# A change to a kernel

A Trainium2 kernel in Tile for eight cores. Each change is traced through the code before it is run; then its result is given, and at the end why.

## The inputs

From the reference program:

~~~python
D_MODEL = 2048
BATCH = 1
SEQ = 512
DEPTH = 1
MLSTM_HEADS = 4
MLSTM_HEAD_DIM = 256
D_MLSTM = MLSTM_HEADS * MLSTM_HEAD_DIM
CHUNK = 128
FOURIER_GROUPS = 4
FOURIER_GROUP_DIM = 256
D_FOURIER = FOURIER_GROUPS * FOURIER_GROUP_DIM
N_BRANCHES = 2
N_EXPERTS = 16
CAPACITY_FACTOR = 2
D_EXPERT = 1024
EPS = 1e-6
N_GATE_COLS = 4 * MLSTM_HEADS
N_IN = 4 * D_MLSTM + D_FOURIER + N_GATE_COLS + N_BRANCHES * D_MODEL
kernel_name = "hybrid_mlstm_fnet_ec_moe_encoder"
_drawn_inputs = setup_float32
def setup_float32(seed: int = 0) -> dict:
    key = jax.random.key(0)
    ks = jax.random.split(key, 16)
    f32 = jnp.float32
    nrm = lambda k, shape, fan_in: jax.random.normal(k, shape, f32) * (fan_in ** -0.5)
    x = jax.random.normal(ks[0], (BATCH, SEQ, D_MODEL), f32)
    norm1_g = 1.0 + 0.02 * jax.random.normal(ks[1], (DEPTH, D_MODEL), f32)
    w_in = nrm(ks[2], (DEPTH, D_MODEL, N_IN), D_MODEL)
    b_i = 0.1 * jax.random.normal(ks[3], (DEPTH, 2, MLSTM_HEADS), f32)
    b_f = 3.0 + 3.0 * jax.random.uniform(ks[4], (DEPTH, 2, MLSTM_HEADS), f32)
    b_if = jnp.stack([b_i[:, 0], b_f[:, 0], b_i[:, 1], b_f[:, 1]], axis=1)
    mh_g = 1.0 + 0.02 * jax.random.normal(ks[5], (DEPTH, D_MLSTM), f32)
    w_a = nrm(ks[6], (DEPTH, D_MLSTM, D_MODEL), D_MLSTM)
    w_b = nrm(ks[7], (DEPTH, D_FOURIER, D_MODEL), D_FOURIER)
    w_out = nrm(ks[8], (DEPTH, D_MODEL, D_MODEL), D_MODEL)
    norm2_g = 1.0 + 0.02 * jax.random.normal(ks[9], (DEPTH, D_MODEL), f32)
    w_router = nrm(ks[10], (DEPTH, D_MODEL, N_EXPERTS), D_MODEL)
    w1 = nrm(ks[11], (DEPTH, N_EXPERTS, D_MODEL, D_EXPERT), D_MODEL)
    w3 = nrm(ks[12], (DEPTH, N_EXPERTS, D_MODEL, D_EXPERT), D_MODEL)
    w2 = nrm(ks[13], (DEPTH, N_EXPERTS, D_EXPERT, D_MODEL), D_EXPERT)
    final_g = 1.0 + 0.02 * jax.random.normal(ks[14], (D_MODEL,), f32)
    return {"x": x, "norm1_g": norm1_g, "w_in": w_in, "b_if": b_if, "mh_g": mh_g,
            "w_a": w_a, "w_b": w_b, "w_out": w_out, "norm2_g": norm2_g,
            "w_router": w_router, "w1": w1, "w3": w3, "w2": w2, "final_g": final_g}
def setup_float32(seed=0):
    import zlib
    import numpy as np
    out = dict(_drawn_inputs(seed))
    spreads = {}
    factors = {'mh_g': 7.095, 'norm2_g': 4.323, 'final_g': 2.786}
    for name, (base, spread) in spreads.items():
        noise = np.random.default_rng([zlib.crc32(name.encode()), seed]).standard_normal(out[name].shape)
        drawn = base * np.exp(spread * noise) if base else spread * noise
        out[name] = __import__('jax').numpy.asarray(drawn.astype(out[name].dtype))
    for name, factor in factors.items():
        out[name] = (out[name] * factor).astype(out[name].dtype)
    return out
def setup_inputs():
    return {k: jnp.asarray(v).astype(jnp.bfloat16) for k, v in setup_float32(0).items()}
~~~

## The kernel

This version passes the check below. Parts that the changes do not touch are left out, as marked.

~~~python
import numpy as np
import concourse.bass as bass
import concourse.tile as tile
from concourse import mybir
from concourse.libnrt import PhysicalAddress
from concourse.replica_groups import get_dma_mask_from_physical, logical_to_physical_core_id
BF = mybir.dt.bfloat16
F16 = mybir.dt.float16
F32 = mybir.dt.float32
I32 = mybir.dt.int32
ALU = mybir.AluOpType
ACT = mybir.ActivationFunctionType
AX = mybir.AxisListType
GROUPS = [list(range(8))]
ALL = ("core_a", "core_b", "hbm")
EPS = 1e-6
NSLOT = 17
def input_shard_spec():
    return {
        "w_a": (None, None, ALL),
        "w_b": (None, None, ALL),
        "w_out": (None, None, ALL),
        "w_router": (None, ALL, None),
        "norm2_g": (None, ALL),
        "final_g": (ALL,),
        "w1": (None, ALL, None, None),
        "w3": (None, ALL, None, None),
        "w2": (None, ALL, None, None),
    }
def _consts():
    c = {}
    t = np.arange(512)
    ph = 2 * np.pi * ((t[:, None] * t[None, :]) % 512) / 512
    cs = np.stack([np.cos(ph), -np.sin(ph)], 0) / np.sqrt(512)
    c["cs"] = cs.reshape(2, 4, 128, 512).transpose(2, 0, 1, 3).reshape(128, 4096).astype(np.float16)
    s = np.arange(128)
    tri = (s[None, :] >= s[:, None]).astype(np.float16)
    c["tri"] = np.concatenate([tri, tri.T], 1)
    pk = np.zeros((128, 128 + 64 + 4), np.float32)
    pk[:, :128] = np.eye(128)
    pk[:, 128:192] = np.arange(64)[None, :]
    pk[:, 192:196] = np.arange(4)[None, :] * 128 + s[:, None]
    c["pk"] = pk
    code = np.zeros((128, 4, 2), np.int32)
    for i in range(4):
        code[:, i, :] = (511 - (i * 128 + s))[:, None]
# ... lines 47 to 61 left out
    return c
def _peer(arm, r):
    phys = logical_to_physical_core_id(arm.logical - arm.logical % 8 + r, arm.node_id_4)
    pa = PhysicalAddress.from_phys(phys, arm.node_id_4)
    return dict(pid=pa.pnc, routing_id=pa.rid, dma_engine_mask=get_dma_mask_from_physical(arm.pa.phys, phys))
def kernel(tc, ins, outs):
# ... lines 68 to 71 left out
    C = {k: nc.inline_tensor(v, name="cst_" + k) for k, v in _consts().items()}
    out = outs[0]
    PE, V, S, P = nc.tensor, nc.vector, nc.scalar, nc.gpsimd
    POOL = mybir.EngineType.Pool
    from contextlib import ExitStack
    with ExitStack() as es:
        sl = es.enter_context(tc.sbuf_pool(name="sl", bufs=1))
        sb = es.enter_context(tc.sbuf_pool(name="sb", bufs=1))
        wk = es.enter_context(tc.sbuf_pool(name="wk", bufs=2))
        ps = es.enter_context(tc.psum_pool(name="ps", bufs=8))
        p1 = p2 = sb
        def bank(shape=(128, 512), dt=F32):
            return ps.tile(list(shape), dt, tag="b", name="bk")
        def slot(i, shape, dt, name):
            return sl.tile(list(shape), dt, tag=f"s{i}", name=name)
        LD = nc.sync.dma_start
        x_in = ins["x"][0, :, :].rearrange("(i p) d -> p i d", p=128)
        win = ins["w_in"][0, :, :].rearrange("(k p) c -> p k c", p=128)
        x01 = [slot(h, [128, 2, 2048], BF, f"x{h}") for h in range(2)]
        pk = sb.tile([128, 196], F32, name="pk")
        P.dma_start(out=pk[:], in_=C["pk"][:, :])
        g1 = sb.tile([128, 16], BF, name="g1")
        P.dma_start(out=g1[:], in_=ins["norm1_g"][0, :].rearrange("(k p) -> p k", p=128))
        for i in range(4):
            LD(out=x01[i // 2][:, i % 2, :], in_=x_in[:, i, :])
        wuc = slot(5, [128, 16, 144], BF, "wuc")
        wkv = slot(4, [128, 16, 256], BF, "wkv")
        def halves(dst, src, n=2):
            w = dst.shape[1] // n
            for h in range(n):
                LD(out=dst[:, h * w : (h + 1) * w, :], in_=src[:, h * w : (h + 1) * w, :])
        halves(wkv[:], win[:, :, bass.ds(par * 1024 + hd * 256 + 1024, 256)])
        LD(out=wuc[:, :, 128:144], in_=win[:, :, 5120:5136])
        halves(wuc[:, :, 0:128], win[:, :, bass.ds(pid * 128 + 4096, 128)])
        pc = sb.tile([128, 784], F16, name="pc")
        LD(out=pc[:], in_=C["pc"][bass.ds(pid, 1), :, :].rearrange("o p c -> (o p) c"))
        bif = sb.tile([128, 16], BF, name="bif")
        LD(out=bif[:], in_=ins["b_if"][0, :, :].rearrange("g h -> (g h)").unsqueeze(0).to_broadcast([128, 16]))
        tri = sb.tile([128, 1024], F16, tag="tri", name="tri")
        V.memset(tri[:, 128:896], 1.0)
        LD(out=tri[:, 0:128], in_=C["tri"][:, 0:128])
        LD(out=tri[:, 896:1024], in_=C["tri"][:, 128:256])
        def wcols(i, name, src):
            t = slot(i, [128, src.shape[1], src.shape[2]], BF, name)
            halves(t[:], src)
            return t
        wq = wcols(6, "wq", win[:, :, bass.ds(hd * 256, 256)])
        wo = wcols(7, "wo", win[:, :, bass.ds(hd * 256 + 3072, 256)])
        mhg = sb.tile([128, 256], BF, name="mhg")
        LD(out=mhg[:], in_=ins["mh_g"][0:1, bass.ds(hd * 256, 256)].to_broadcast([128, 256]))
        wgb = wcols(9, "wgb", win[:, :, bass.ds(pid * 256 + 7184, 256)])
        csn = slot(12, [128, 2, 4, 512], F16, "csn")
        LD(out=csn[:], in_=C["cs"][:, :].rearrange("p (c i j) -> p c i j", c=2, i=4))
        wga = wcols(8, "wga", win[:, :, bass.ds(pid * 256 + 5136, 256)])
        wab = slot(10, [128, 16, 256], BF, "wab")
        wbt, wat = wab[:, 0:8, :], wab[:, 8:16, :]
        LD(out=wbt, in_=ins["w_b"][0, :, :].rearrange("(k p) c -> p k c", p=128))
        LD(out=wat, in_=ins["w_a"][0, :, :].rearrange("(k p) c -> p k c", p=128))
        wot = wcols(11, "wou", ins["w_out"][0, :, :].rearrange("(k p) c -> p k c", p=128))
        g2 = sb.tile([128, 2], BF, name="g2")
        LD(out=g2[:], in_=ins["norm2_g"][0, :].rearrange("(k p) -> p k", p=128))
        wr = sb.tile([128, 2, 16], BF, name="wr")
        LD(out=wr[:], in_=ins["w_router"][0, :, :].rearrange("(k p) e -> p k e", p=128))
        code = sb.tile([128, 4, 2], I32, name="code")
        LD(out=code[:], in_=C["code"][:, :].rearrange("p (i e) -> p i e", e=2))
        fg = sb.tile([128, 256], BF, name="fg")
        LD(out=fg[:], in_=ins["final_g"][:].unsqueeze(0).to_broadcast([128, 256]))
        EW = []
        for e in range(2):
            for cq in range(4):
                for wn in ("w1", "w3"):
                    EW.append((16, ins[wn][0, e, :, cq * 256 : (cq + 1) * 256].rearrange("(k p) c -> p k c", p=128)))
        for cq in range(4):
            for e in range(2):
                EW.append((8, ins["w2"][0, e, :, cq * 512 : (cq + 1) * 512].rearrange("(k p) c -> p k c", p=128)))
        ESLOT = [13, 14, 15, 16, 12, 7, 4, 2, 3, 8, 9, 10, 5, 1, 0, 6, 13, 14, 15, 16, 12, 7, 4, 2]
        etile = []
        def load_experts(n):
            for _ in range(n):
                j = len(etile)
                etile.append(wcols(ESLOT[j], f"ew{j}", EW[j][1]))
        eye32, iota, tok = pk[:, 0:128], pk[:, 128:192], pk[:, 192:196]
        dft = pc[:, 0:512].rearrange("p (c k) -> p c k", c=2)
        jpos, ssum = pc[:, 512:768], pc[:, 768:784]
        eyeb = sb.tile([128, 128], BF, name="eyeb")
        V.tensor_copy(eyeb[:], eye32)
        eyeh = sb.tile([128, 128], F16, name="eyeh")
        V.tensor_copy(eyeh[:], eye32)
        g1f = sb.tile([128, 16], F32, name="g1f")
        V.tensor_copy(g1f[:], g1[:])
        ST = sb.tile([128, 3, 4, 2, 33], F16, name="ST")
        P.memset(ST[:], 0.0)
        sel = sb.tile([33, 2, 128], BF, name="sel")
# ... lines 165 to 167 left out
        Mr = sb.tile([33, 512], BF, name="Mr")
        P.memset(Mr[:], 0.0)
        vaug = sb.tile([128, 4, 257], F16, tag="vaug", name="vaug")
        P.memset(vaug[:, :, 256:257], 1.0)
        sqv = sb.tile([128, 1], BF, name="sqv")
        P.memset(sqv[:], 0.0625)
        sqo = sb.tile([128, 16], BF, name="sqo")
        P.memset(sqo[:], 1.0)
        S.preload_act_table_set("natural_log_exp_and_others")
        hTs = [slot(2 + h, [128, 8, 512], F16, f"hT{h}") for h in range(2)]
        def hT(k, ts=slice(0, 512)):
            return hTs[k // 8][:, k % 8, ts]
        for i in range(4):
# ... lines 181 to 191 left out
        ss = sb.tile([128, 4], F32, name="ss")
# ... lines 193 to 195 left out
        lnm = sb.tile([128, 4], F32, name="lnm")
        S.activation(lnm[:], ss[:], ACT.Ln, scale=1.0 / 2048, bias=EPS)
        rstd = sb.tile([128, 4], F32, name="rstd")
        S.activation(rstd[:], lnm[:], ACT.Exp, scale=-0.5)
        rstdh = sb.tile([128, 4], F32, name="rstdh")
        V.tensor_scalar(out=rstdh[:], in0=rstd[:], scalar1=0.5, scalar2=None, op0=ALU.mult)
        xo = sb.tile([128, 4, 256], BF, name="xo")
        for h in range(2):
            P.tensor_copy(xo[:, 2 * h : 2 * h + 2, :], x01[h][:, :, bass.ds(pid * 256, 256)])
        mask = sb.tile([128, 2, 4, 256], BF, tag="m4a", name="mask")
# ... lines 206 to 208 left out
        kvu = sb.tile([128, 3, 512], F16, tag="kvu", name="kvu")
        kvb = sb.tile([128, 2, 3, 512], F16, tag="kvb", name="kvb")
# ... lines 211 to 214 left out
        bifx = sb.tile([128, 16], F32, name="bifx")
# ... lines 216 to 223 left out
        rbc = sb.tile([128, 512], F32, name="rbc")
        S.activation(rbc[:], prb[:], ACT.Copy)
        gt = sb.tile([128, 4, 16], F32, name="gt")
# ... lines 227 to 236 left out
        rbo = sb.tile([128, 256], F32, name="rbo")
        V.tensor_copy(rbo[:], rbc[:, bass.ds(par * 256, 256)])
        rso = sb.tile([128, 2], F32, name="rso")
        V.tensor_copy(rso[:], rstdh[:, bass.ds(par * 2, 2)])
        V.tensor_tensor(out=kvu[:, 2, :], in0=pu[:], in1=rbc[:], op=ALU.mult)
        with tc.collective(replica_groups=GROUPS, shared_outs=[kvb[:]], sems=1, stream="kvu") as cc:
# ... lines 243 to 245 left out
            P.tensor_copy(kvb[:, bass.ds(par, 1), :, :], kvu[:].unsqueeze(1))
            cc.wait_inc(cc.sems[0], 16, acquire=[kvb[:]])
        load_experts(4)
        qT = sb.tile([128, 2, 256], F16, name="qT")
        for m in range(2):
            pq = bank((128, 256))
            for k in range(16):
                PE.matmul(pq[:], wq[:, k, m * 128 : (m + 1) * 128], hown[:, k, :], start=k == 0, stop=k == 15)
            V.scalar_tensor_tensor(out=qT[:, m, :], in0=pq[:], scalar=1.0 / 16, in1=rbo[:], op0=ALU.mult, op1=ALU.mult)
        gsel = p1.tile([128, 4, 4, 1], F32, name="gsel")
        V.tensor_copy(gsel[:], gt[:].rearrange("p i (g h) -> p i g h", h=4)[:, :, :, bass.ds(hd, 1)])
        gs = gsel[:].rearrange("p i g o -> p i (g o)")
        z, li = gs[:, :, 1:4:2], gs[:, :, 0:4:2]
        ab = p1.tile([128, 4, 2], F32, name="ab")
        S.activation(ab[:], z, ACT.Abs)
        S.activation(ab[:], ab[:], ACT.Exp, scale=-1.0)
        S.activation(ab[:], ab[:], ACT.Ln, bias=1.0)
        mn = p1.tile([128, 4, 2], F32, name="mn")
        V.tensor_scalar(out=mn[:], in0=z, scalar1=0.0, scalar2=None, op0=ALU.min)
        nlf = p1.tile([128, 4, 2], F32, name="nlf")
        V.tensor_tensor(out=nlf[:], in0=ab[:], in1=mn[:], op=ALU.subtract)
        for kind, src, cols in ((0, nlf[:, :, 0:1], slice(0, 1)), (1, nlf[:, :, 1:2], slice(32, 33)), (2, li, slice(0, 33, 32))):
            V.tensor_copy(ST[:, kind, :, 0, cols], src)
            V.tensor_tensor(out=ST[:, kind, :, 1, cols], in0=src, in1=ST[:, kind, :, 0, cols], op=ALU.subtract)
        prow = bank((33, 512))
        n = 0
# ... lines 272 to 283 left out
        nB = p1.tile([33, 512], F32, tag="nB", name="nB")
        S.activation(nB[:], prow[:], ACT.Copy)
        arow = p1.tile([33, 512], F32, tag="arow", name="arow")
        V.tensor_tensor(out=arow[:], in0=pli[:], in1=nB[:], op=ALU.add)
        V.tensor_tensor_scan(out=Mr[0:1, :], data0=arow[0:1, :], data1=arow[0:1, :], initial=0.0, op0=ALU.max, op1=ALU.max)
        V.tensor_tensor_scan(out=Mr[32:33, ::-1], data0=arow[32:33, ::-1], data1=arow[32:33, ::-1], initial=0.0, op0=ALU.max, op1=ALU.max)
        Mo = p1.tile([33, 256], BF, name="Mo")
        V.tensor_copy(Mo[:], Mr[:, bass.ds(par * 256, 256)])
        fl = p1.tile([33, 256], F32, name="fl")
        V.tensor_tensor(out=fl[:], in0=nB[:, bass.ds(par * 256, 256)], in1=Mo[:], op=ALU.subtract)
# ... lines 294 to 298 left out
        acol = p1.tile([128, 4, 33], F32, name="acol")
        V.tensor_copy(acol[:], pac[:, 0:4, :])
        floor = p1.tile([128, 2, 33], F32, name="floor")
        S.activation(floor[:], pac[:, 4:6, :], ACT.Exp)
        mhh = sb.tile([128, 256], F32, name="mhh")
        P.tensor_scalar(out=mhh[:], in0=mhg[:], scalar1=0.5, scalar2=None, op0=ALU.mult)
        og = sb.tile([128, 2, 256], F32, tag="og", name="og")
        for m in range(2):
# ... lines 307 to 309 left out
            tho = wk.tile([128, 256], F32, tag="hh", name="tho")
            S.activation(tho[:], po[:], ACT.Tanh, scale=rso[:, m : m + 1])
            V.scalar_tensor_tensor(out=og[:, m, :], in0=tho[:], scalar=1.0, in1=mhh[:], op0=ALU.add, op1=ALU.mult)
        zs = sb.tile([128, 4, 256], F16, tag="zs", name="zs")
        for hf in range(2):
            pz = bank((128, 2, 256))
            for q in range(2):
                i = hf * 2 + q
                for c in range(2):
                    PE.matmul(pz[:, q, :], kvb[:, c, 2, i * 128 : (i + 1) * 128], dft[:, c, :], start=c == 0, stop=c == 1)
            S.activation(zs[:, hf * 2 : hf * 2 + 2, :], pz[:], ACT.Copy)
        pvt = bank((128, 4, 256), F16)
        for i in range(4):
            for c in range(2):
                PE.transpose(pvt[:, i, c * 128 : (c + 1) * 128], kvb[:, 1, c, i * 128 : (i + 1) * 128], eyeh[:])
        V.tensor_copy(vaug[:, :, 0:256], pvt[:])
        puf = bank()
        for i in range(4):
            PE.matmul(puf[:], zs[:, i, 0:128], csn[:, 0, i, :], start=i == 0, stop=False)
            PE.matmul(puf[:], zs[:, i, 128:256], csn[:, 1, i, :], start=False, stop=i == 3)
        uf = sb.tile([128, 512], F16, tag="uf", name="uf")
        V.tensor_copy(uf[:], puf[:])
        ufev = slot(6, [128, 8, 512], F16, "ufev")
        with tc.collective(replica_groups=GROUPS, shared_outs=[ufev[:]], sems=1, stream="uf") as cc:
            inc = cc.remote_dma_broadcast_einops(ufev[:], uf[:], remote_sem=cc.sems[0], repeat="R p f -> S p R f")
            cc.wait_inc(cc.sems[0], inc, acquire=[ufev[:]])
        Wt = slot(4, [128, 2, 4, 256], F32, "Wt")
        for d in range(2):
            for hf in range(2):
                pa = bank((128, 2, 256))
                for q in range(2):
                    s_ = hf * 2 + q
# ... lines 342 to 344 left out
        PT = sb.tile([128, 2, 4, 256], F16, tag="m4b", name="PT")
        for hf in range(2):
# ... lines 347 to 354 left out
        def branch_gate(b, m):
            pg = bank()
            wg = wgb if b else wga
            for k in range(16):
                PE.matmul(pg[:], wg[:, k, m * 128 : (m + 1) * 128], hT(k), start=k == 0, stop=k == 15)
            gp = wk.tile([128, 512], F32, tag="gp", name="gp")
            V.tensor_tensor(out=gp[:], in0=pg[:], in1=rbc[:], op=ALU.mult)
            S.activation(gates[:, b, m, :], gp[:], ACT.Tanh, scale=0.5)
        hmT = sb.tile([128, 2, 256], F16, name="hmT")
        hms = []
        for m in range(2):
            pn = []
            rr = []
            for d in range(2):
# ... lines 369 to 371 left out
                r_ = wk.tile([128, 1], F32, tag="r_", bufs=4, name="r_")
                V.scalar_tensor_tensor(out=r_[:], in0=pd_[:, 256:257], scalar=-1.0, in1=floor[:, m, 32 * d : 32 * d + 1], op0=ALU.mult, op1=ALU.max)
                V.tensor_tensor(out=r_[:], in0=r_[:], in1=pd_[:, 256:257], op=ALU.max)
                V.reciprocal(r_[:], r_[:])
                pn.append(pd_)
                rr.append(r_)
            hf_ = wk.tile([128, 256], F32, tag="hf_", name="hf_")
            S.activation(hf_[:], pn[0][:, 0:256], ACT.Copy, scale=rr[0][:])
            hh = wk.tile([128, 256], F32, tag="hh", name="hh")
            V.scalar_tensor_tensor(out=hh[:], in0=pn[1][:, 0:256], scalar=rr[1][:], in1=hf_[:], op0=ALU.mult, op1=ALU.add)
            sq = wk.tile([128, 1], F32, tag="sq", name="sq")
            S.activation(hf_[:], hh[:], ACT.Square, accum_out=sq[:])
            S.activation(sq[:], sq[:], ACT.Ln, scale=1.0 / 256, bias=EPS)
            S.activation(sq[:], sq[:], ACT.Exp, scale=-0.5)
            hm = wk.tile([128, 256], F16, tag="hm", name="hm")
            V.scalar_tensor_tensor(out=hm[:], in0=hh[:], scalar=sq[:], in1=og[:, m, :], op0=ALU.mult, op1=ALU.mult)
            hms.append(hm)
        branch_gate(1, 0)
        phT = bank((128, 2, 256), F16)
        for m in range(2):
            for c in range(2):
                PE.transpose(phT[:, c, m * 128 : (m + 1) * 128], hms[m][:, c * 128 : (c + 1) * 128], eyeh[:])
        V.tensor_copy(hmT[:], phT[:])
        hmev = slot(1, [128, 8, 2, 256], F16, "hmev")
        with tc.collective(replica_groups=GROUPS, shared_outs=[hmev[:]], sems=1, stream="hm") as cc:
            inc = cc.remote_dma_broadcast_einops(hmev[:].rearrange("p r c t -> p r (c t)"), hmT[:].rearrange("p c t -> p (c t)"), remote_sem=cc.sems[0], repeat="R p f -> S p R f")
            cc.wait_inc(cc.sems[0], inc, acquire=[hmev[:]])
        load_experts(3)
        mg = sb.tile([128, 2, 512], F16, tag="kvu", name="mg")
        mev = [slot(0, [128, 8, 512], F16, "mev0"), None]
        for m in range(2):
# ... lines 403 to 408 left out
            yb = wk.tile([128, 512], F32, tag="yb", bufs=1, name="yb")
# ... lines 410 to 414 left out
            ya = wk.tile([128, 512], F32, tag="gp", name="ya")
# ... lines 416 to 419 left out
            with tc.collective(replica_groups=GROUPS, shared_outs=[mev[m][:]], sems=1, stream=f"m{m}") as cc:
                inc = cc.remote_dma_broadcast_einops(mev[m][:], mg[:, m, :], remote_sem=cc.sems[0], repeat="R p f -> S p R f")
                cc.wait_inc(cc.sems[0], inc, acquire=[mev[m][:]])
        load_experts(7)
        pxo = bank((128, 2, 512), BF)
        for n_ in range(2):
            for i in range(4):
                PE.transpose(pxo[:, n_, i * 128 : (i + 1) * 128], xo[:, i, n_ * 128 : (n_ + 1) * 128], eyeb[:])
        xoT = sb.tile([128, 2, 512], BF, tag="vaug", name="xoT")
        S.activation(xoT[:], pxo[:], ACT.Copy)
        g2f = sb.tile([128, 2], F32, name="g2f")
        V.tensor_copy(g2f[:], g2[:])
        x1h = sb.tile([128, 2, 512], F16, name="x1h")
        gh = sb.tile([128, 2, 512], F16, tag="og", name="gh")
        gl = sb.tile([128, 2, 512], F16, tag="tri", name="gl")
        sq1 = sb.tile([128, 2, 512], BF, tag="nB", name="sq1")
# ... lines 436 to 440 left out
        for n_ in range(2):
            x1 = wk.tile([128, 512], F32, tag="gp", name="x1")
# ... lines 443 to 448 left out
        for n_ in range(2):
            PE.matmul(plg[:], wr[:, n_, :], gh[:, n_, :], start=n_ == 0, stop=False)
            PE.matmul(plg[:], wr[:, n_, :], gl[:, n_, :], start=False, stop=n_ == 1)
        for n_ in range(2):
            PE.matmul(psq[:], sqo[:], sq1[:, n_, :], start=n_ == 0, stop=n_ == 1)
        lgm = p2.tile([16, 4, 512], F16, tag="m4a", name="lgm")
        sqm = lgm[:, 2:4, :].bitcast(BF)
        S.activation(lgm[:, 0, :], plg[:], ACT.Copy)
        S.activation(sqm[:, 0, :], psq[:], ACT.Copy)
        V.tensor_tensor(out=lgm[:, 1, :], in0=plg[:], in1=lgm[:, 0, :], op=ALU.subtract)
        V.tensor_tensor(out=sqm[:, 1, :], in0=psq[:], in1=sqm[:, 0, :], op=ALU.subtract)
        lgev = p2.tile([128, 4, 512], F16, tag="m4b", name="lgev")
        with tc.collective(replica_groups=GROUPS, shared_outs=[lgev[:]], sems=1, stream="lg") as cc:
            inc = cc.remote_dma_broadcast_einops(lgev[:].rearrange("p a f -> p (a f)"), lgm[:].rearrange("p a f -> p (a f)"), remote_sem=cc.sems[0], repeat="R p f -> S (R p) f")
            cc.wait_inc(cc.sems[0], inc, acquire=[lgev[:]])
        pxg = bank((128, 4, 256), F16)
        for i in range(4):
            for n_ in range(2):
                PE.transpose(pxg[:, i, n_ * 128 : (n_ + 1) * 128], gh[:, n_, i * 128 : (i + 1) * 128], eyeh[:])
        xgm = p2.tile([128, 4, 256], BF, tag="zs", name="xgm")
        V.tensor_copy(xgm[:], pxg[:])
        xev = [slot(0, [128, 8, 2, 256], BF, "xev0"), slot(6, [128, 8, 2, 256], BF, "xev1")]
        with tc.collective(replica_groups=GROUPS, shared_outs=[xev[0][:], xev[1][:]], sems=1, stream="xg") as cc:
            inc = 0
            for h in range(2):
                inc += cc.remote_dma_broadcast_einops(xev[h][:].rearrange("p r i d -> p r (i d)"), xgm[:, 2 * h : 2 * h + 2, :].rearrange("p i d -> p (i d)"), remote_sem=cc.sems[0], repeat="R p f -> S p R f")
            cc.wait_inc(cc.sems[0], inc, acquire=[xev[0][:], xev[1][:]])
        S.preload_act_table_set("natural_log_exp_and_others")
        pl = bank((128, 4, 32))
        sqev = lgev[:, 2:4, :].bitcast(BF)
        for i in range(4):
            ts_ = slice(i * 128, (i + 1) * 128)
            PE.matmul(pl[:, i, 16:17], sqev[:, 0, ts_], sqv[:], start=True, stop=False)
            PE.matmul(pl[:, i, 16:17], sqev[:, 1, ts_], sqv[:], start=False, stop=True)
        for i in range(4):
            ts_ = slice(i * 128, (i + 1) * 128)
            PE.matmul(pl[:, i, 0:16], lgev[:, 0, ts_], ssum, start=True, stop=False)
            PE.matmul(pl[:, i, 0:16], lgev[:, 1, ts_], ssum, start=False, stop=True)
        rs2 = p2.tile([128, 4], F32, name="rs2")
        S.activation(rs2[:], pl[:, :, 16], ACT.Ln, scale=1.0 / 2048, bias=EPS)
        S.activation(rs2[:], rs2[:], ACT.Exp, scale=-0.5)
        mx = p2.tile([128, 4], F32, name="mx")
        V.reduce_max(mx[:], pl[:, :, 0:16], axis=AX.X)
        V.scalar_tensor_tensor(out=mx[:], in0=mx[:], scalar=-1.0, in1=rs2[:], op0=ALU.mult, op1=ALU.mult)
        ex = p2.tile([128, 4, 16], F32, name="ex")
        den = p2.tile([128, 4], F32, name="den")
        for i in range(4):
            S.activation(ex[:, i, :], pl[:, i, 0:16], ACT.Exp, scale=rs2[:, i : i + 1], bias=mx[:, i : i + 1], accum_out=den[:, i : i + 1])
        V.reciprocal(den[:], den[:])
        aff = p2.tile([128, 4, 2], F32, name="aff")
        V.tensor_tensor(out=aff[:], in0=ex[:, :, 0:2], in1=den[:].unsqueeze(2).to_broadcast([128, 4, 2]), op=ALU.mult)
        key = p2.tile([128, 4, 2], F32, name="key")
        V.tensor_scalar(out=key[:], in0=aff[:], scalar1=1e-30, scalar2=None, op0=ALU.add)
        ki = key[:].bitcast(I32)
        V.tensor_scalar(out=ki, in0=ki, scalar1=-512, scalar2=None, op0=ALU.bitwise_and)
        V.tensor_tensor(out=ki, in0=ki, in1=code[:], op=ALU.bitwise_or)
        nkey = p2.tile([128, 4, 2], F32, name="nkey")
        V.tensor_scalar(out=nkey[:], in0=key[:], scalar1=-1.0, scalar2=None, op0=ALU.mult)
        rank = p2.tile([128, 4, 2], F32, name="rank")
# ... lines 508 to 511 left out
        for i in range(4):
            jk1 = wk.tile([128, 512], BF, tag="rj", bufs=2, name="jk1")
            V.tensor_scalar(out=jk1[:], in0=pbk[0][:], scalar1=key[:, i, 0:1], scalar2=0.0, op0=ALU.is_gt, op1=ALU.add, accum_out=rank[:, i, 0:1])
            jk2 = wk.tile([128, 512], BF, tag="rj2", bufs=2, name="jk2")
            S.activation(jk2[:], pbk[1][:], ACT.Sign, bias=nkey[:, i, 1:2], accum_out=rank[:, i, 1:2])
        V.tensor_scalar(out=rank[:, :, 1:2], in0=rank[:, :, 1:2], scalar1=511.0, scalar2=0.5, op0=ALU.add, op1=ALU.mult)
        Sel = p2.tile([128, 4, 128], BF, tag="nB", name="Sel")
        Gt = p2.tile([128, 4, 128], BF, tag="arow", name="Gt")
# ... lines 520 to 525 left out
        xg = p2.tile([128, 16, 128], BF, tag="kvb", name="xg")
        for g in range(4):
# ... lines 528 to 532 left out
            if g % 2 == 0:
                V.tensor_copy(xg[:, g * 4 : g * 4 + 4, :], pxe[:])
            else:
                S.activation(xg[:, g * 4 : g * 4 + 4, :], pxe[:], ACT.Copy)
        pG = bank((128, 512), BF)
        for i in range(4):
            PE.transpose(pG[:, i * 128 : (i + 1) * 128], Gt[:, i, :], eyeb[:])
        Gm = p2.tile([128, 512], BF, tag="uf", name="Gm")
        V.tensor_scalar(out=Gm[:], in0=pG[:], scalar1=0.5, scalar2=None, op0=ALU.mult)
        Gev = slot(11, [128, 8, 512], BF, "Gev")
        with tc.collective(replica_groups=GROUPS, shared_outs=[Gev[:]], sems=1, stream="G") as cc:
            inc = cc.remote_dma_broadcast_einops(Gev[:], Gm[:], remote_sem=cc.sems[0], repeat="R p f -> S p R f")
            cc.wait_inc(cc.sems[0], inc, acquire=[Gev[:]])
        load_experts(10)
        actT = p2.tile([128, 2, 8, 64], BF, tag="tri", name="actT")
        for e in range(2):
            for cq in range(4):
                w13 = etile[(e * 4 + cq) * 2 : (e * 4 + cq) * 2 + 2]
                pab = [bank((128, 2, 64)), bank((128, 2, 64))]
                for w_ in range(2):
                    for f in range(2):
                        for k in range(16):
                            PE.matmul(pab[w_][:, f, :], w13[w_][:, k, f * 128 : (f + 1) * 128], xg[:, k, e * 64 : (e + 1) * 64], start=k == 0, stop=k == 15)
                th = wk.tile([128, 2, 64], F32, tag="th", bufs=2, name="th")
                S.activation(th[:], pab[0][:], ACT.Tanh, scale=0.5)
                sa = wk.tile([128, 2, 64], F32, tag="sa", bufs=2, name="sa")
                V.scalar_tensor_tensor(out=sa[:], in0=th[:], scalar=1.0, in1=pab[0][:], op0=ALU.add, op1=ALU.mult)
                V.tensor_tensor(out=actT[:, e, cq * 2 : cq * 2 + 2, :], in0=sa[:], in1=pab[1][:], op=ALU.mult)
        ysb = p2.tile([128, 2048], BF, tag="m4a", name="ysb")
        for cq in range(4):
            w2c = etile[16 + cq * 2 : 18 + cq * 2]
            py = bank()
            for k in range(8):
# ... lines 566 to 569 left out
            else:
                S.activation(ysb[:, cq * 512 : (cq + 1) * 512], py[:], ACT.Copy)
        yev = p2.tile([128, 8, 256], BF, tag="m4b", name="yev")
        with tc.collective(replica_groups=GROUPS, shared_outs=[yev[:]], sems=1, stream="y") as cc:
            inc = cc.remote_dma_broadcast_einops(yev[:], ysb[:].rearrange("p (s f) -> p s f", s=8), remote_sem=cc.sems[0], rearrange="R p S f -> S p R f")
            cc.wait_inc(cc.sems[0], inc, acquire=[yev[:]])
        fm = p2.tile([128, 4, 129], F32, tag="og", name="fm")
        fev = [slot(8 + i, [128, 8, 129], F32, f"fev{i}") for i in range(4)]
        S.preload_act_table_set("natural_log_exp_and_others")
        for i in range(4):
            po2 = bank((128, 256))
            ts_ = slice(i * 128, (i + 1) * 128)
            for n_ in range(2):
                PE.matmul(po2[:, n_ * 128 : (n_ + 1) * 128], x1h[:, n_, ts_], eyeh[:], start=n_ == 0, stop=False)
            for r in range(8):
                PE.matmul(po2[:], Gev[:, r, ts_], yev[:, r, :], start=False, stop=r == 7)
            ssf = fm[:, i, 128:129]
            jk3 = wk.tile([128, 256], BF, tag="rj", bufs=2, name="jk3")
            S.activation(jk3[:], po2[:], ACT.Square, accum_out=ssf)
            V.tensor_tensor(out=fm[:, i, 0:128].bitcast(BF), in0=po2[:], in1=fg[:], op=ALU.mult)
            with tc.collective(replica_groups=GROUPS, shared_outs=[fev[i][:]], sems=1, stream=f"f{i}") as cc:
                inc = cc.remote_dma_broadcast_einops(fev[i][:], fm[:, i, :], remote_sem=cc.sems[0], repeat="R p f -> S p R f")
                cc.wait_inc(cc.sems[0], inc, acquire=[fev[i][:]])
        for i in range(4):
            rs3 = wk.tile([128, 1], F32, tag="rs3", bufs=4, name="rs3")
            V.reduce_sum(rs3[:], fev[i][:, :, 128:129].rearrange("p r o -> p (r o)"), axis=AX.X)
            S.activation(rs3[:], rs3[:], ACT.Ln, scale=1.0 / 2048, bias=EPS)
            S.activation(rs3[:], rs3[:], ACT.Exp, scale=-0.5)
            ob = slot((0, 1, 3, 5)[i], [128, 8, 256], BF, "ob")
            V.tensor_scalar(out=ob[:], in0=fev[i][:, :, 0:128].bitcast(BF), scalar1=rs3[:], scalar2=None, op0=ALU.mult)
            nc.sync.dma_start(out=out[0, i * 128 : (i + 1) * 128, :], in_=ob[:].rearrange("p r d -> p (r d)"))
~~~

## The check

Each version is built for the chip and then run in the instruction-level simulator with its race detector on. The run must end, and the outputs must be finite and agree with the reference within bounds. A version can fail by a data race, a semaphore race, a deadlock, NaN or inf, wrong values, a read of memory that it has not written, or a refusal by the build. The simulator fills memory that was never written with NaN and refuses most reads of bytes that still belong to an earlier tile. Tile gives a tile its slot at its first write; tiles of one tag take their slots in the order in which the code first writes them, while other ready work may be reordered; a deadlock over slots is found when the kernel is built.

## Change 1, to the kernel above

~~~diff
--- before.py
+++ after.py
@@ -14,7 +14,7 @@
 GROUPS = [list(range(8))]
 ALL = ("core_a", "core_b", "hbm")
 EPS = 1e-6
-NSLOT = 17
+DEPTH = 3
 def input_shard_spec():
     return {
         "w_a": (None, None, ALL),
@@ -31,8 +31,8 @@
     c = {}
     t = np.arange(512)
     ph = 2 * np.pi * ((t[:, None] * t[None, :]) % 512) / 512
-    cs = np.stack([np.cos(ph), -np.sin(ph)], 0) / np.sqrt(512)
-    c["cs"] = cs.reshape(2, 4, 128, 512).transpose(2, 0, 1, 3).reshape(128, 4096).astype(np.float16)
+    cs = np.stack([np.cos(ph), -np.sin(ph)], 0)[:, :128] / np.sqrt(512)
+    c["cs"] = cs.reshape(2, 128, 128, 4).transpose(1, 0, 3, 2).reshape(128, 1024).astype(np.float16)
     s = np.arange(128)
     tri = (s[None, :] >= s[:, None]).astype(np.float16)
     c["tri"] = np.concatenate([tri, tri.T], 1)
@@ -89,11 +89,12 @@
         win = ins["w_in"][0, :, :].rearrange("(k p) c -> p k c", p=128)
         x01 = [slot(h, [128, 2, 2048], BF, f"x{h}") for h in range(2)]
         pk = sb.tile([128, 196], F32, name="pk")
-        P.dma_start(out=pk[:], in_=C["pk"][:, :])
-        g1 = sb.tile([128, 16], BF, name="g1")
-        P.dma_start(out=g1[:], in_=ins["norm1_g"][0, :].rearrange("(k p) -> p k", p=128))
+        LD(out=pk[:], in_=C["pk"][:, :])
+        g1 = sb.tile([16, 128], BF, name="g1")
         for i in range(4):
             LD(out=x01[i // 2][:, i % 2, :], in_=x_in[:, i, :])
+            if i == 0:
+                LD(out=g1[:], in_=ins["norm1_g"][0, :].rearrange("(k p) -> k p", p=128))
         wuc = slot(5, [128, 16, 144], BF, "wuc")
         wkv = slot(4, [128, 16, 256], BF, "wkv")
         def halves(dst, src, n=2):
@@ -120,8 +121,8 @@
         mhg = sb.tile([128, 256], BF, name="mhg")
         LD(out=mhg[:], in_=ins["mh_g"][0:1, bass.ds(hd * 256, 256)].to_broadcast([128, 256]))
         wgb = wcols(9, "wgb", win[:, :, bass.ds(pid * 256 + 7184, 256)])
-        csn = slot(12, [128, 2, 4, 512], F16, "csn")
-        LD(out=csn[:], in_=C["cs"][:, :].rearrange("p (c i j) -> p c i j", c=2, i=4))
+        csn = sb.tile([128, 2, 4, 128], F16, name="csn")
+        LD(out=csn[:], in_=C["cs"][:, :].rearrange("p (c b a) -> p c b a", c=2, b=4))
         wga = wcols(8, "wga", win[:, :, bass.ds(pid * 256 + 5136, 256)])
         wab = slot(10, [128, 16, 256], BF, "wab")
         wbt, wat = wab[:, 0:8, :], wab[:, 8:16, :]
@@ -144,12 +145,20 @@
         for cq in range(4):
             for e in range(2):
                 EW.append((8, ins["w2"][0, e, :, cq * 512 : (cq + 1) * 512].rearrange("(k p) c -> p k c", p=128)))
-        ESLOT = [13, 14, 15, 16, 12, 7, 4, 2, 3, 8, 9, 10, 5, 1, 0, 6, 13, 14, 15, 16, 12, 7, 4, 2]
+        ESLOT = [13, 12, 14, 15, 16, 7, 4, 2, 3, 8, 9, 10, 5, 1, 11, 0, 6, 12, 14, 15, 16, 7, 4, 2]
         etile = []
+        ring = []
         def load_experts(n):
             for _ in range(n):
                 j = len(etile)
-                etile.append(wcols(ESLOT[j], f"ew{j}", EW[j][1]))
+                t = slot(ESLOT[j], [128, EW[j][0], 4096 // EW[j][0]], BF, f"ew{j}")
+                w = EW[j][0] // 2
+                for h in range(2):
+                    ld = LD(out=t[:, h * w : (h + 1) * w, :], in_=EW[j][1][:, h * w : (h + 1) * w, :])
+                    ring.append(ld.ins)
+                    if len(ring) > DEPTH:
+                        tc.add_manual_dep(ld.ins, ring[-1 - DEPTH].name, mybir.DependencyInfo(mybir.DependencyClass.Sync, mybir.DependencyReason.DATA), reason="bounded run-ahead of the weight loads")
+                etile.append(t)
         eye32, iota, tok = pk[:, 0:128], pk[:, 128:192], pk[:, 192:196]
         dft = pc[:, 0:512].rearrange("p (c k) -> p c k", c=2)
         jpos, ssum = pc[:, 512:768], pc[:, 768:784]
@@ -158,7 +167,9 @@
         eyeh = sb.tile([128, 128], F16, name="eyeh")
         V.tensor_copy(eyeh[:], eye32)
         g1f = sb.tile([128, 16], F32, name="g1f")
-        V.tensor_copy(g1f[:], g1[:])
+        pg1 = bank((128, 16), BF)
+        PE.transpose(pg1[:], g1[:], eyeb[0:16, 0:16])
+        V.tensor_copy(g1f[:], pg1[:])
         ST = sb.tile([128, 3, 4, 2, 33], F16, name="ST")
         P.memset(ST[:], 0.0)
         sel = sb.tile([33, 2, 128], BF, name="sel")
@@ -260,6 +271,7 @@
         S.activation(ab[:], z, ACT.Abs)
         S.activation(ab[:], ab[:], ACT.Exp, scale=-1.0)
         S.activation(ab[:], ab[:], ACT.Ln, bias=1.0)
+        S.preload_act_table_set("exp_and_others")
         mn = p1.tile([128, 4, 2], F32, name="mn")
         V.tensor_scalar(out=mn[:], in0=z, scalar1=0.0, scalar2=None, op0=ALU.min)
         nlf = p1.tile([128, 4, 2], F32, name="nlf")
@@ -310,25 +322,38 @@
             tho = wk.tile([128, 256], F32, tag="hh", name="tho")
             S.activation(tho[:], po[:], ACT.Tanh, scale=rso[:, m : m + 1])
             V.scalar_tensor_tensor(out=og[:, m, :], in0=tho[:], scalar=1.0, in1=mhh[:], op0=ALU.add, op1=ALU.mult)
-        zs = sb.tile([128, 4, 256], F16, tag="zs", name="zs")
+        pzs = []
         for hf in range(2):
             pz = bank((128, 2, 256))
             for q in range(2):
                 i = hf * 2 + q
                 for c in range(2):
                     PE.matmul(pz[:, q, :], kvb[:, c, 2, i * 128 : (i + 1) * 128], dft[:, c, :], start=c == 0, stop=c == 1)
-            S.activation(zs[:, hf * 2 : hf * 2 + 2, :], pz[:], ACT.Copy)
+            pzs.append(pz)
+        z1 = wk.tile([128, 2, 256], F32, tag="gp", name="z1")
+        S.activation(z1[:], pzs[1][:], ACT.Copy)
+        ac = wk.tile([128, 2, 256], F32, tag="yb", bufs=1, name="ac")
+        V.tensor_tensor(out=ac[:], in0=pzs[0][:], in1=z1[:], op=ALU.add)
+        bd = wk.tile([128, 2, 2, 128], F32, tag="gp", name="bd")
+        V.tensor_tensor(out=bd[:].rearrange("p q c d -> p q (c d)"), in0=pzs[0][:], in1=z1[:], op=ALU.subtract)
+        Y = sb.tile([128, 4, 2, 128], F16, tag="zs", name="Y")
+        for b_, op in ((0, ALU.add), (2, ALU.subtract)):
+            P.tensor_tensor(out=Y[:, b_, :, :].rearrange("p c d -> p (c d)"), in0=ac[:, 0, :], in1=ac[:, 1, :], op=op)
+        V.tensor_tensor(out=Y[:, 1, 0, :], in0=bd[:, 0, 0, :], in1=bd[:, 1, 1, :], op=ALU.subtract)
+        V.tensor_tensor(out=Y[:, 1, 1, :], in0=bd[:, 0, 1, :], in1=bd[:, 1, 0, :], op=ALU.add)
+        V.tensor_tensor(out=Y[:, 3, 0, :], in0=bd[:, 0, 0, :], in1=bd[:, 1, 1, :], op=ALU.add)
+        V.tensor_tensor(out=Y[:, 3, 1, :], in0=bd[:, 0, 1, :], in1=bd[:, 1, 0, :], op=ALU.subtract)
         pvt = bank((128, 4, 256), F16)
         for i in range(4):
             for c in range(2):
                 PE.transpose(pvt[:, i, c * 128 : (c + 1) * 128], kvb[:, 1, c, i * 128 : (i + 1) * 128], eyeh[:])
         V.tensor_copy(vaug[:, :, 0:256], pvt[:])
-        puf = bank()
-        for i in range(4):
-            PE.matmul(puf[:], zs[:, i, 0:128], csn[:, 0, i, :], start=i == 0, stop=False)
-            PE.matmul(puf[:], zs[:, i, 128:256], csn[:, 1, i, :], start=False, stop=i == 3)
+        puf = bank((128, 4, 128))
+        for b_ in (1, 3, 0, 2):
+            for c in range(2):
+                PE.matmul(puf[:, b_, :], Y[:, b_, c, :], csn[:, c, b_, :], start=c == 0, stop=c == 1)
         uf = sb.tile([128, 512], F16, tag="uf", name="uf")
-        V.tensor_copy(uf[:], puf[:])
+        V.tensor_copy(uf[:].rearrange("p (a b) -> p b a", b=4), puf[:])
         ufev = slot(6, [128, 8, 512], F16, "ufev")
         with tc.collective(replica_groups=GROUPS, shared_outs=[ufev[:]], sems=1, stream="uf") as cc:
             inc = cc.remote_dma_broadcast_einops(ufev[:], uf[:], remote_sem=cc.sems[0], repeat="R p f -> S p R f")
@@ -380,9 +405,8 @@
             hh = wk.tile([128, 256], F32, tag="hh", name="hh")
             V.scalar_tensor_tensor(out=hh[:], in0=pn[1][:, 0:256], scalar=rr[1][:], in1=hf_[:], op0=ALU.mult, op1=ALU.add)
             sq = wk.tile([128, 1], F32, tag="sq", name="sq")
-            S.activation(hf_[:], hh[:], ACT.Square, accum_out=sq[:])
-            S.activation(sq[:], sq[:], ACT.Ln, scale=1.0 / 256, bias=EPS)
-            S.activation(sq[:], sq[:], ACT.Exp, scale=-0.5)
+            S.activation(hf_[:], hh[:], ACT.Square, scale=1.0 / 16, accum_out=sq[:])
+            P.tensor_scalar(out=sq[:], in0=sq[:], scalar1=EPS, scalar2=-0.5, op0=ALU.add, op1=ALU.pow)
             hm = wk.tile([128, 256], F16, tag="hm", name="hm")
             V.scalar_tensor_tensor(out=hm[:], in0=hh[:], scalar=sq[:], in1=og[:, m, :], op0=ALU.mult, op1=ALU.mult)
             hms.append(hm)
@@ -458,22 +482,20 @@
         V.tensor_tensor(out=lgm[:, 1, :], in0=plg[:], in1=lgm[:, 0, :], op=ALU.subtract)
         V.tensor_tensor(out=sqm[:, 1, :], in0=psq[:], in1=sqm[:, 0, :], op=ALU.subtract)
         lgev = p2.tile([128, 4, 512], F16, tag="m4b", name="lgev")
-        with tc.collective(replica_groups=GROUPS, shared_outs=[lgev[:]], sems=1, stream="lg") as cc:
+        xev = [slot(0, [128, 8, 2, 256], BF, "xev0"), slot(6, [128, 8, 2, 256], BF, "xev1")]
+        xgm = p2.tile([128, 4, 256], BF, tag="zs", name="xgm")
+        with tc.collective(replica_groups=GROUPS, shared_outs=[lgev[:], xev[0][:], xev[1][:]], sems=2, stream="lg") as cc:
             inc = cc.remote_dma_broadcast_einops(lgev[:].rearrange("p a f -> p (a f)"), lgm[:].rearrange("p a f -> p (a f)"), remote_sem=cc.sems[0], repeat="R p f -> S (R p) f")
+            pxg = bank((128, 4, 256), F16)
+            for i in range(4):
+                for n_ in range(2):
+                    PE.transpose(pxg[:, i, n_ * 128 : (n_ + 1) * 128], gh[:, n_, i * 128 : (i + 1) * 128], eyeh[:])
+            V.tensor_copy(xgm[:], pxg[:])
+            inx = 0
+            for h in range(2):
+                inx += cc.remote_dma_broadcast_einops(xev[h][:].rearrange("p r i d -> p r (i d)"), xgm[:, 2 * h : 2 * h + 2, :].rearrange("p i d -> p (i d)"), remote_sem=cc.sems[1], repeat="R p f -> S p R f")
             cc.wait_inc(cc.sems[0], inc, acquire=[lgev[:]])
-        pxg = bank((128, 4, 256), F16)
-        for i in range(4):
-            for n_ in range(2):
-                PE.transpose(pxg[:, i, n_ * 128 : (n_ + 1) * 128], gh[:, n_, i * 128 : (i + 1) * 128], eyeh[:])
-        xgm = p2.tile([128, 4, 256], BF, tag="zs", name="xgm")
-        V.tensor_copy(xgm[:], pxg[:])
-        xev = [slot(0, [128, 8, 2, 256], BF, "xev0"), slot(6, [128, 8, 2, 256], BF, "xev1")]
-        with tc.collective(replica_groups=GROUPS, shared_outs=[xev[0][:], xev[1][:]], sems=1, stream="xg") as cc:
-            inc = 0
-            for h in range(2):
-                inc += cc.remote_dma_broadcast_einops(xev[h][:].rearrange("p r i d -> p r (i d)"), xgm[:, 2 * h : 2 * h + 2, :].rearrange("p i d -> p (i d)"), remote_sem=cc.sems[0], repeat="R p f -> S p R f")
-            cc.wait_inc(cc.sems[0], inc, acquire=[xev[0][:], xev[1][:]])
-        S.preload_act_table_set("natural_log_exp_and_others")
+            cc.wait_inc(cc.sems[1], inx, acquire=[xev[0][:], xev[1][:]])
         pl = bank((128, 4, 32))
         sqev = lgev[:, 2:4, :].bitcast(BF)
         for i in range(4):
@@ -485,8 +507,8 @@
             PE.matmul(pl[:, i, 0:16], lgev[:, 0, ts_], ssum, start=True, stop=False)
             PE.matmul(pl[:, i, 0:16], lgev[:, 1, ts_], ssum, start=False, stop=True)
         rs2 = p2.tile([128, 4], F32, name="rs2")
-        S.activation(rs2[:], pl[:, :, 16], ACT.Ln, scale=1.0 / 2048, bias=EPS)
-        S.activation(rs2[:], rs2[:], ACT.Exp, scale=-0.5)
+        V.tensor_scalar(out=rs2[:], in0=pl[:, :, 16], scalar1=1.0 / 2048, scalar2=EPS, op0=ALU.mult, op1=ALU.add)
+        P.tensor_scalar(out=rs2[:], in0=rs2[:], scalar1=-0.5, scalar2=None, op0=ALU.pow)
         mx = p2.tile([128, 4], F32, name="mx")
         V.reduce_max(mx[:], pl[:, :, 0:16], axis=AX.X)
         V.scalar_tensor_tensor(out=mx[:], in0=mx[:], scalar=-1.0, in1=rs2[:], op0=ALU.mult, op1=ALU.mult)
@@ -539,10 +561,6 @@
             PE.transpose(pG[:, i * 128 : (i + 1) * 128], Gt[:, i, :], eyeb[:])
         Gm = p2.tile([128, 512], BF, tag="uf", name="Gm")
         V.tensor_scalar(out=Gm[:], in0=pG[:], scalar1=0.5, scalar2=None, op0=ALU.mult)
-        Gev = slot(11, [128, 8, 512], BF, "Gev")
-        with tc.collective(replica_groups=GROUPS, shared_outs=[Gev[:]], sems=1, stream="G") as cc:
-            inc = cc.remote_dma_broadcast_einops(Gev[:], Gm[:], remote_sem=cc.sems[0], repeat="R p f -> S p R f")
-            cc.wait_inc(cc.sems[0], inc, acquire=[Gev[:]])
         load_experts(10)
         actT = p2.tile([128, 2, 8, 64], BF, tag="tri", name="actT")
         for e in range(2):
@@ -559,6 +577,10 @@
                 V.scalar_tensor_tensor(out=sa[:], in0=th[:], scalar=1.0, in1=pab[0][:], op0=ALU.add, op1=ALU.mult)
                 V.tensor_tensor(out=actT[:, e, cq * 2 : cq * 2 + 2, :], in0=sa[:], in1=pab[1][:], op=ALU.mult)
         ysb = p2.tile([128, 2048], BF, tag="m4a", name="ysb")
+        Gev = slot(13, [128, 8, 512], BF, "Gev")
+        with tc.collective(replica_groups=GROUPS, shared_outs=[Gev[:]], sems=1, stream="G") as cc:
+            inc = cc.remote_dma_broadcast_einops(Gev[:], Gm[:], remote_sem=cc.sems[0], repeat="R p f -> S p R f")
+            cc.wait_inc(cc.sems[0], inc, acquire=[Gev[:]])
         for cq in range(4):
             w2c = etile[16 + cq * 2 : 18 + cq * 2]
             py = bank()
@@ -575,26 +597,34 @@
             cc.wait_inc(cc.sems[0], inc, acquire=[yev[:]])
         fm = p2.tile([128, 4, 129], F32, tag="og", name="fm")
         fev = [slot(8 + i, [128, 8, 129], F32, f"fev{i}") for i in range(4)]
-        S.preload_act_table_set("natural_log_exp_and_others")
-        for i in range(4):
-            po2 = bank((128, 256))
-            ts_ = slice(i * 128, (i + 1) * 128)
-            for n_ in range(2):
-                PE.matmul(po2[:, n_ * 128 : (n_ + 1) * 128], x1h[:, n_, ts_], eyeh[:], start=n_ == 0, stop=False)
-            for r in range(8):
-                PE.matmul(po2[:], Gev[:, r, ts_], yev[:, r, :], start=False, stop=r == 7)
-            ssf = fm[:, i, 128:129]
-            jk3 = wk.tile([128, 256], BF, tag="rj", bufs=2, name="jk3")
-            S.activation(jk3[:], po2[:], ACT.Square, accum_out=ssf)
-            V.tensor_tensor(out=fm[:, i, 0:128].bitcast(BF), in0=po2[:], in1=fg[:], op=ALU.mult)
-            with tc.collective(replica_groups=GROUPS, shared_outs=[fev[i][:]], sems=1, stream=f"f{i}") as cc:
-                inc = cc.remote_dma_broadcast_einops(fev[i][:], fm[:, i, :], remote_sem=cc.sems[0], repeat="R p f -> S p R f")
-                cc.wait_inc(cc.sems[0], inc, acquire=[fev[i][:]])
-        for i in range(4):
-            rs3 = wk.tile([128, 1], F32, tag="rs3", bufs=4, name="rs3")
-            V.reduce_sum(rs3[:], fev[i][:, :, 128:129].rearrange("p r o -> p (r o)"), axis=AX.X)
-            S.activation(rs3[:], rs3[:], ACT.Ln, scale=1.0 / 2048, bias=EPS)
-            S.activation(rs3[:], rs3[:], ACT.Exp, scale=-0.5)
+        for i in range(4):
+            P.memset(fev[i][:], 0.0)
+        with tc.collective(replica_groups=GROUPS, shared_outs=[t[:] for t in fev], sems=4, stream="f") as cc:
+            for i in range(4):
+                po2 = bank((128, 256))
+                ts_ = slice(i * 128, (i + 1) * 128)
+                for n_ in range(2):
+                    PE.matmul(po2[:, n_ * 128 : (n_ + 1) * 128], x1h[:, n_, ts_], eyeh[:], start=n_ == 0, stop=False)
+                for r in range(8):
+                    PE.matmul(po2[:], Gev[:, r, ts_], yev[:, r, :], start=False, stop=r == 7)
+                jk3 = wk.tile([128, 256], BF, tag="rj", bufs=2, name="jk3")
+                S.activation(jk3[:], po2[:], ACT.Square, scale=2048 ** -0.5, accum_out=fm[:, i, 128:129])
+                V.tensor_tensor(out=fm[:, i, 0:128].bitcast(BF), in0=po2[:], in1=fg[:], op=ALU.mult)
+                for arm in tc.SwitchCoreId([POOL]):
+                    me = arm.logical % 8
+                    cc.remote_dma(fev[i][:, me, :], fm[:, i, :], remote_sem=cc.sems[i], **_peer(arm, 0))
+                    if me == 0:
+                        n = 0
+                        base = arm.logical - me
+                        for r in range(8):
+                            src = logical_to_physical_core_id(base + r, arm.node_id_4)
+                            n += bin(get_dma_mask_from_physical(src, arm.pa.phys)).count("1")
+                        cc.wait_inc(cc.sems[i], n, acquire=[fev[i][:]])
+        rs3 = p2.tile([128, 4], F32, name="rs3")
+        for i in range(4):
+            V.reduce_sum(rs3[:, i : i + 1], fev[i][:, :, 128:129].rearrange("p r o -> p (r o)"), axis=AX.X)
+            P.tensor_scalar(out=rs3[:, i : i + 1], in0=rs3[:, i : i + 1], scalar1=EPS, scalar2=-0.5, op0=ALU.add, op1=ALU.pow)
             ob = slot((0, 1, 3, 5)[i], [128, 8, 256], BF, "ob")
-            V.tensor_scalar(out=ob[:], in0=fev[i][:, :, 0:128].bitcast(BF), scalar1=rs3[:], scalar2=None, op0=ALU.mult)
+            V.tensor_scalar(out=ob[:, 0:5, :], in0=fev[i][:, 0:5, 0:128].bitcast(BF), scalar1=rs3[:, i : i + 1], scalar2=None, op0=ALU.mult)
+            S.activation(ob[:, 5:8, :], fev[i][:, 5:8, 0:128].bitcast(BF), ACT.Copy, scale=rs3[:, i : i + 1])
             nc.sync.dma_start(out=out[0, i * 128 : (i + 1) * 128, :], in_=ob[:].rearrange("p r d -> p (r d)"))
~~~

### Trace

1. Hunks, in order.
 - `NSLOT` goes and `DEPTH = 3` arrives.
 - `c["cs"]` shrinks to [128, 1024], and `csn` moves from slot 12 to pool `sb`.
 - `pk` and `g1` load on the SP queue. `g1` becomes [16, 128], transposed on PE through a new bank `pg1`.
 - `ESLOT` is reordered, and `load_experts` gains manual dependencies.
 - A table preload `exp_and_others` is added and two others go.
 - The sequence DFT becomes radix 4: `z1`, `ac`, `bd`, `Y` on tags gp, yb, gp, zs.
 - Three Ln/Exp pairs become `pow` on Pool (`sq`, `rs2`, `rs3`).
 - Collectives "lg" and "xg" merge, with two semaphores.
 - `Gev` moves from slot 11 to slot 13 and its collective moves later.
 - The four final broadcasts become sends to rank 0 in one collective with four semaphores. `ob` is split between V and S.

2. `g1`: the load writes g1[k, p] = norm1_g[128k+p]. `PE.transpose(pg1[:], g1[:], eyeb[0:16, 0:16])` contracts over 16 partitions and gives [128, 16], the layout that `g1f` had before. Is `eyeb` written by then? `V.tensor_copy(eyeb[:], eye32)` stands above it. The output is BF, as is the input, which the Trainium skill's PSUM page requires of a transpose. That page also warns that 2-byte transposes write in pairs; 16 contiguous columns are eight aligned pairs. Sound.

3. The table `cs`. `[:, :128]` keeps t = 0..127. Reshape (2,128,128,4) splits k = 4a+b, and the transpose gives p, c, b, a. The load `"p (c b a) -> p c b a"` with b=4 makes csn[p,c,b,a] the cos or -sin at t=p, k=4a+b, over sqrt(512). The shape 2*4*128 = 1024 matches.

4. The radix-4 algebra. The old sum was re*cos + im*(-sin), the real part of (re + j im)e^{+jθ}. With t = 128i+p, the factor e^{+j2π·128i·k/512} is j^{ib}. So Y0 = z0+z1+z2+z3, Y1 = (z0-z2)+j(z1-z3), Y2 = z0-z1+z2-z3, Y3 = (z0-z2)-j(z1-z3).
 In the code, `pzs[0]` holds i=0,1 and `pzs[1]` holds i=2,3, so ac[q] = z_q+z_{q+2} and bd[q] = z_q-z_{q+2}. Y[1] re is bd0.re - bd1.im, and im is bd0.im + bd1.re: right. Y[3] has both signs flipped: right. Y[0] and Y[2] are ac0 ± ac1: right. Are the signs perhaps those of e^{-jθ}? The retained -sin on the second half settles +j.

5. `puf[:, b_, :]`: four groups in one bank, order 1, 3, 0, 2, each c=0 start and c=1 stop. A start clears the bank's written bits, not its data, as the skill's PSUM page states, and each group has ended before the next starts, so nothing is lost. Output is [d, a], and `uf[:].rearrange("p (a b) -> p b a", b=4)` puts it at 4a+b. Engine legality: Pool's two `tensor_tensor` read `ac` and write `Y`, all SBUF; the V operations on `pzs[0]` have one PSUM input and `z1` in SBUF. `z1` and `bd` take the two gp slots of 2048 bytes each, and the next gp tile, in `branch_gate`, waits for z1's last reader, the `bd` subtraction, which waits on nothing later. No cycle.

6. Weight slots by hand. Loads 0-3 go to 13, 12, 14, 15, and slot 12 is now free from the start. Loads 4-6: 16, 7, 4. Loads 7-13: 2, 3, 8, 9, 10, 5, 1, unchanged. Loads 14-23: 11, 0, 6, 12, 14, 15, 16, 7, 4, 2. Trip j=14 takes slot 11, whose `wou` readers precede the router. j=15 takes slot 0 after `xev0`, and j=16 slot 6 after `xev1`, both read while `xg` is built, before `load_experts(10)`. j=17 takes slot 12 after ew1, read in the first e=0, cq=0 trip. j=23 takes slot 2 after ew7, read in e=0, cq=3. Shapes: 4096//16 = 256 and 4096//8 = 512 match `EW`.

7. Do the manual dependencies deadlock? After the append, `ring[-1 - DEPTH]` is the half-load three earlier, first used for the fourth half. Each edge points backward, if the first argument is the dependent, as the `reason` string suggests. Loads 0-15, all that the w1/w3 loop needs, wait only on earlier loads and on tiles consumed before that loop. Loads 17-23 wait on readers in that loop, whose own tiles are among 0-15. Acyclic.

8. `Gev` in slot 13 follows ew0, read in the first expert trip, and no later load names slot 13. `Gm` sits in tag uf with no later tenant. In the code "G" stands after the w1/w3 loop and before "y", the same order on all cores. `Gev` is read only in the final loop, after its `wait_inc`.

9. Merged collective. `lgev` uses sems[0] with `inc`, and both `xev` halves use sems[1] with `inx`, so no wait can be met by the other's increments. Could xev0 land over a `mev0` that a slow core still reads? The slot's first write in program order is this collective, and `xev` is in its shared outputs, so readiness follows the release of `mev0`, read for x1 before `lgm`. `xgm` in zs follows `Y`, whose readers are long done. The transposes inside need only `gh`, available already, so Pool's second send waits on work that does not wait on Pool.

10. `pow`. Square with scale 1/16 sums hh²/256, then (s+EPS)^-0.5: same value. rs2: V multiplies by 1/2048 and adds EPS from PSUM into SBUF, then Pool raises it in SBUF. rs3: Square with scale 2048^-0.5 sums over 256 columns per rank, eight ranks giving the mean over 2048. All bases are positive, and Pool touches no PSUM. The skill does not list pow for Pool; the operation is a `tensor_scalar` on float32. After the `Ln` of `ab`, no printed line uses Ln, and Exp and Tanh share `exp_and_others`, as the ScalarE page states.

11. Final collective. Every core sends fm[:, i, :] into rank 0's fev[i][:, me, :]: eight disjoint rows of 129 words. Rank 0 waits on sems[i] for the sum over r of the popcount of the mask from r to itself, the same function and argument order as `_peer` uses on the sender. Each i has its own semaphore, so i=1 arrivals cannot satisfy i=0. Does Pool on rank 0 stall the others? It waits for i=0 before sending its own i=1, while the other ranks never wait, so their sends proceed. Its own i=0 send precedes its wait.

12. On ranks 1-7 fev receives nothing. Does the read there hit unwritten bytes? `P.memset(fev[i][:], 0.0)` writes all 8*129 words first, before the collective offers the buffers, so on rank 0 the zeroing is also ordered before arrivals. Those ranks then compute rs3 = EPS^-0.5 = 1000 and ob = 0, finite. Their `out` is zero, where it used to be the full result; this matters if the check compares every core's copy. The printed lines do not say which copy is compared, and the explicit zeroing fits a design where rank 0's counts.

13. `ob`: V scales rows 0-4, S rows 5-7 with a per-partition scale in Copy, as with `hf_`. Together they cover 8 rows, and the store reads both. Slots 0, 1, 3, 5 hold ew15, ew13, ew8, ew12, all consumed w1/w3 tiles; fev's slots 8-11 hold ew9, ew10, ew11, ew14, likewise.

14. Space: `csn` adds 2048 bytes and `g1` about 224. The total cannot be formed, since the tiles `gates` and `hown` are declared in lines left out. `_consts` is partly left out, but `cs` is printed whole.

15. Weighing. The algebra, slots and semaphores close. The riskiest new access is the read of `fev` outside rank 0, closed against unwritten memory by the `P.memset` line. What remains is the zero output on ranks 1-7 (wrong values if all are compared), then SBUF space and Pool's pow. The forecast is a pass.

Verdict before the run: it passes the check (chance of passing: 73 in 100).

### Result

The version was refused by the build.

~~~text
AssertionError: tensor_scalar on nc.gpsimd: op0=add and op1=pow must each be one of bypass, add, subtract, mult, max, min, is_equal, is_gt, is_ge, is_le, is_lt, the Pool engine's TENSOR_SCALAR op set (neuron-cc: NCC_IXCG966 "Instruction engine check failed (Pool)"; a bit-vector op pair is a Vector-engine-only form there, NCC_IBIR766). not_equal and the bit-vector ops run on nc.vector.tensor_scalar; divide, pow, mod and abs_max on neither engine's tensor_scalar
~~~

## Trying a fix

The message says that `tensor_scalar` on `nc.gpsimd` was given op0=add and op1=pow, that Pool's set lacks pow, and that pow runs on neither engine's `tensor_scalar`. In code order the first line with that pair is the change's `P.tensor_scalar` on `sq`; the `rs3` line has the same pair, and the `rs2` line has pow as op0. Step 10 checked the values and left Pool's support open. Moving the lines to `V` would therefore fail as well. A repair has to form (s + EPS)^-0.5 otherwise at all three places. Ln followed by Exp with scale -0.5 on ScalarE does so, as `rstd` already does. The 1/16 and 2048^-0.5 factors inside the Squares and the VectorE scaling of `rs2` stay; EPS becomes the Ln bias for `sq` and `rs3`.

~~~diff
--- before.py
+++ after.py
@@ -407,5 +407,6 @@
             sq = wk.tile([128, 1], F32, tag="sq", name="sq")
             S.activation(hf_[:], hh[:], ACT.Square, scale=1.0 / 16, accum_out=sq[:])
-            P.tensor_scalar(out=sq[:], in0=sq[:], scalar1=EPS, scalar2=-0.5, op0=ALU.add, op1=ALU.pow)
+            S.activation(sq[:], sq[:], ACT.Ln, bias=EPS)
+            S.activation(sq[:], sq[:], ACT.Exp, scale=-0.5)
             hm = wk.tile([128, 256], F16, tag="hm", name="hm")
             V.scalar_tensor_tensor(out=hm[:], in0=hh[:], scalar=sq[:], in1=og[:, m, :], op0=ALU.mult, op1=ALU.mult)
@@ -509,5 +510,6 @@
         rs2 = p2.tile([128, 4], F32, name="rs2")
         V.tensor_scalar(out=rs2[:], in0=pl[:, :, 16], scalar1=1.0 / 2048, scalar2=EPS, op0=ALU.mult, op1=ALU.add)
-        P.tensor_scalar(out=rs2[:], in0=rs2[:], scalar1=-0.5, scalar2=None, op0=ALU.pow)
+        S.activation(rs2[:], rs2[:], ACT.Ln)
+        S.activation(rs2[:], rs2[:], ACT.Exp, scale=-0.5)
         mx = p2.tile([128, 4], F32, name="mx")
         V.reduce_max(mx[:], pl[:, :, 0:16], axis=AX.X)
@@ -624,5 +626,6 @@
         for i in range(4):
             V.reduce_sum(rs3[:, i : i + 1], fev[i][:, :, 128:129].rearrange("p r o -> p (r o)"), axis=AX.X)
-            P.tensor_scalar(out=rs3[:, i : i + 1], in0=rs3[:, i : i + 1], scalar1=EPS, scalar2=-0.5, op0=ALU.add, op1=ALU.pow)
+            S.activation(rs3[:, i : i + 1], rs3[:, i : i + 1], ACT.Ln, bias=EPS)
+            S.activation(rs3[:, i : i + 1], rs3[:, i : i + 1], ACT.Exp, scale=-0.5)
             ob = slot((0, 1, 3, 5)[i], [128, 8, 256], BF, "ob")
             V.tensor_scalar(out=ob[:, 0:5, :], in0=fev[i][:, 0:5, 0:128].bitcast(BF), scalar1=rs3[:, i : i + 1], scalar2=None, op0=ALU.mult)
~~~

No pow remains, and Ln and Exp with these operands were accepted in the kernel before the change. The three values are unchanged, and EPS is added once each. No tile or slot is added. The build stopped early, so later parts are untested: SBUF space with `csn` in `sb`, the manual dependencies, the final sends to rank 0 with their counts, and the zero output elsewhere. The table sets now switch again around Ln, as they did around `sq` before. Chance of passing: 70 in 100.

The patched version passed the check.

The run confirms that no other line of the change fails the check; the patched version was not run on a chip. The patch cures the fault and gives up the change's Pool powers and its Ln-free code after `ab`. The forecast's "Ln and Exp with these operands were accepted" is false: before the change, `rs2`'s Ln read `pl[:, :, 16]` with a scale and a bias, and the Ln of `sq` and that of `rs3` each had a scale.

## Why change 1 failed

The deciding rule is the build's, as its message states: each op of a `tensor_scalar` must belong to the set of the engine that issues it. Before the change these three places took their inverse square roots as Ln and Exp activations on the Scalar engine, and the printed lines held no pow, so the rule had nothing to refuse there.

On a chip. The build refuses this version, so no program exists and nothing reaches a chip.

The trace in hindsight. Step 10 went wrong. It noted "the operation is a `tensor_scalar` on float32" and passed on. It tested the arithmetic, the memory space and the dtype, but not whether the engine's instruction accepts the op. The printed code gave a warning: the Pool `tensor_scalar` on `mhh` uses mult, and pow occurs nowhere in the printed lines before the change. Three new lines thus rested on one unproved op. Step 15 did name Pool's pow as a residue, yet forecast a pass.

Step 11 is also false where it says of Pool on rank 0 "It waits for i=0 before sending its own i=1": `cc.wait_inc` only declares a count, and holds later accesses of the acquired `fev[i]`, not Pool. The conclusion that the sends proceed still holds. The doubt in steps 12 and 15 about zero output on ranks 1 to 7 did not fail the check: the patched version keeps that code and passes.

To carry over. When a change puts an op such as pow into a `tensor_scalar`, check that op against the set this instruction form accepts on the engine that issues it; pow is in neither Pool's set nor the Vector engine's. Right arithmetic and SBUF operands do not settle it.
